# A change to a kernel

A Trainium2 kernel in Tile for eight cores. Each change is traced through the code before it is run; then its result is given, and at the end why.

## The inputs

From the reference program:

~~~python
D_MODEL = 1024
BATCH = 1
SEQ = 512
DEPTH = 1
HEAD_DIM = 64
A_HEADS = 8
A_KV_HEADS = 2
A_WINDOW = 128
B_HEADS = 8
B_KV_GROUPS = 2
CMP_BLOCK = 32
CMP_STRIDE = 16
CMP_HIDDEN = 256
SLC_BLOCK = 64
SLC_TOPK = 16
NSA_WINDOW = 512
NUM_BUCKETS = 32
MAX_DISTANCE = 128
D_FF = 2816
CONV_WIDTH = 3
Q_BLOCK = 128
EPS = 1e-6
NEG = -1e30
BIG = 1e30
A_Q_DIM = A_HEADS * HEAD_DIM
A_KV_DIM = A_KV_HEADS * HEAD_DIM
B_Q_DIM = B_HEADS * HEAD_DIM
B_KV_DIM = B_KV_GROUPS * HEAD_DIM
B_GATE_DIM = 3 * B_HEADS
IN_SPLITS = (A_Q_DIM, A_KV_DIM, A_KV_DIM, B_Q_DIM, B_KV_DIM, B_KV_DIM, B_KV_DIM, B_KV_DIM, B_KV_DIM, B_KV_DIM, B_GATE_DIM, D_MODEL, D_MODEL)
IN_DIM = sum(IN_SPLITS)
IN_OFFSETS = tuple(int(o) for o in np.cumsum(IN_SPLITS)[:-1])
kernel_name = 'hybrid_swa_nsa_convffn'
_drawn_inputs = setup_float32
def setup_float32(seed: int = 0) -> dict:
    key = jax.random.key(0)
    ks = jax.random.split(key, 20)
    f32 = jnp.float32
    def nrm(k, shape, scale):
        return jax.random.normal(k, shape, f32) * scale
    L, D = DEPTH, D_MODEL
    cmp_in = CMP_BLOCK * HEAD_DIM
    return {
        'x': nrm(ks[0], (BATCH, SEQ, D), 1.0),
        'norm_mix': 1.0 + nrm(ks[1], (L, D), 0.02),
        'w_in': nrm(ks[2], (L, D, IN_DIM), D ** -0.5),
        'attn_sinks': nrm(ks[3], (L, A_HEADS), 0.5),
        'cmp_pos_k': nrm(ks[4], (L, CMP_BLOCK, HEAD_DIM), 0.1),
        'cmp_w1_k': nrm(ks[5], (L, cmp_in, CMP_HIDDEN), cmp_in ** -0.5),
        'cmp_w2_k': nrm(ks[6], (L, CMP_HIDDEN, HEAD_DIM), CMP_HIDDEN ** -0.5),
        'cmp_pos_v': nrm(ks[7], (L, CMP_BLOCK, HEAD_DIM), 0.1),
        'cmp_w1_v': nrm(ks[8], (L, cmp_in, CMP_HIDDEN), cmp_in ** -0.5),
        'cmp_w2_v': nrm(ks[9], (L, CMP_HIDDEN, HEAD_DIM), CMP_HIDDEN ** -0.5),
        'w_up_a': nrm(ks[10], (L, A_Q_DIM, D), A_Q_DIM ** -0.5),
        'w_up_b': nrm(ks[11], (L, B_Q_DIM, D), B_Q_DIM ** -0.5),
        'w_out': nrm(ks[12], (L, D, D), D ** -0.5),
        'norm_ffn': 1.0 + nrm(ks[13], (L, D), 0.02),
        'w_ffn_in': nrm(ks[14], (L, D, 2 * D_FF), D ** -0.5),
        'conv_w': nrm(ks[15], (L, CONV_WIDTH, 2 * D_FF), CONV_WIDTH ** -0.5),
        'conv_b': nrm(ks[16], (L, 2 * D_FF), 0.01),
        'w_ffn_out': nrm(ks[17], (L, D_FF, D), D_FF ** -0.5),
        'rel_bias_table': nrm(ks[18], (NUM_BUCKETS, A_HEADS + B_HEADS), 0.5),
        'norm_final': 1.0 + nrm(ks[19], (D,), 0.02),
    }
def setup_float32(seed=0):
    import zlib
    import numpy as np
    out = dict(_drawn_inputs(seed))
    spreads = {}
    factors = {'norm_mix': 8.0,
     'attn_sinks': 51.86,
     'cmp_pos_k': 8.0,
     'cmp_pos_v': 10.525,
     'norm_ffn': 3.65,
     'conv_b': 7.658,
     'norm_final': 8.065}
    for name, (base, spread) in spreads.items():
        noise = np.random.default_rng([zlib.crc32(name.encode()), seed]).standard_normal(out[name].shape)
        drawn = base * np.exp(spread * noise) if base else spread * noise
        out[name] = __import__('jax').numpy.asarray(drawn.astype(out[name].dtype))
    for name, factor in factors.items():
        out[name] = (out[name] * factor).astype(out[name].dtype)
    return out
def setup_inputs():
    return {k: jnp.asarray(v).astype(jnp.bfloat16) for k, v in setup_float32(0).items()}
~~~

## The kernel

This version passes the check below. Parts that the changes do not touch are left out, as marked.

~~~python
import dataclasses
import math
import numpy as np
import ml_dtypes
from concourse import bass, mybir
AF = mybir.ActivationFunctionType
ALU = mybir.AluOpType
AX = mybir.AxisListType
BF = mybir.dt.bfloat16
F32 = mybir.dt.float32
HF = mybir.dt.float16
I32 = mybir.dt.int32
NEGV = -1e30
EPS = 1e-6
def input_shard_spec():
    eight = ("core_a", "core_b", "hbm")
    return {"w_ffn_out": (None, eight, None)}
def _bucket(d):
    d = np.maximum(d, 0)
    large = 16 + (np.log(np.maximum(d, 1).astype(np.float32) / np.float32(16)) / np.float32(math.log(8.0)) * np.float32(16)).astype(np.int32)
    return np.where(d < 16, d, np.minimum(large, 31))
def _constants():
# ... lines 23 to 30 left out
    cb = np.concatenate([eye, anti, anti31, sel4], axis=1).astype(bf)
# ... lines 32 to 34 left out
    oh = np.zeros((33, 2048), np.float32)
    def put(col, dist, ok):
        if ok:
            oh[int(_bucket(np.array(dist))), col] = 1.0
        else:
            oh[32, col] = 1.0
# ... lines 41 to 48 left out
    def __init__(self, tc, engine):
        self._tc, self._engine = tc, engine
    def __getattr__(self, name):
        call = getattr(self._engine, name)
        def pinned(*args, **kwargs):
            return self._tc.keep_in_program_order(call(*args, **kwargs))
        return pinned
def kernel(tc, ins, outs):
    nc = tc.nc
    cb_np, cf_np, oh_np = _constants()
    cb_d = nc.inline_tensor(cb_np, "const_cb")
    cf_d = nc.inline_tensor(cf_np, "const_cf")
    oh_d = nc.inline_tensor(oh_np, "const_oh")
    scr = nc.dram_tensor("scr_bias", [2, 2048], BF)
    xscr = nc.dram_tensor("scr_x2", [64, 1024], F32)
    ds = bass.ds
    ACT, DVE, PE, SP, POOL = (_InOrder(tc, e) for e in (nc.scalar, nc.vector, nc.tensor, nc.sync, nc.gpsimd))
    x = ins["x"][0]
    w_in = ins["w_in"][0].rearrange("(k p) n -> p k n", p=128)
    with (
        tc.sbuf_pool(name="c", bufs=1) as cp,
        tc.sbuf_pool(name="w", bufs=2) as wp,
        tc.sbuf_pool(name="w4", bufs=4) as wp4,
        tc.sbuf_pool(name="w3", bufs=3) as wp3,
        tc.psum_pool(name="mm", bufs=4) as pmm,
        tc.psum_pool(name="pt", bufs=2) as ppt,
        tc.psum_pool(name="py", bufs=1) as ppy,
        tc.psum_pool(name="sm", bufs=1) as psm,
    ):
        every1 = cp.tile([128, 8, 512], HF, name="every1")
        gall = cp.tile([128, 8, 128], BF, name="gall")
        hidall = cp.tile([128, 8, 32], HF, name="hidall")
        yall = cp.tile([128, 8, 64], BF, name="yall")
        h2all = [cp.tile([128, 8, 8, 32], BF, name=f"h2all{h}") for h in range(2)]
        rsall = [cp.tile([128, 8, 256], BF, name=f"rsall{h}") for h in range(2)]
        ogall = [cp.tile([128, 8, 256], BF, name=f"ogall{h}") for h in range(2)]
        shared = [every1[:], gall[:], hidall[:], yall[:]] + [t[:] for t in h2all + rsall + ogall]
        zero = cp.tile([128, 512], BF, name="zero")
        DVE.memset(zero[:], 0.0)
        psw = psm.tile([128, 512], F32, name="sm")
        for i in range(6):
            PE.matmul(psw[:], lhsT=zero[:, 0:128], rhs=zero[:], start=True, stop=True)
        cb = cp.tile([128, 416], BF, name="cb")
        ACT.dma_start(out=cb[:, 0:128], in_=cb_d[:, 0:128])
        ident, anti, anti31, sel4 = cb[:, 0:128], cb[:, 128:256], cb[:, 256:288], cb[:, 288:416]
        xt = [cp.tile([128, 1024], BF, name=f"xt{t}") for t in range(4)]
        for t in range(4):
            SP.dma_start(out=xt[t][:], in_=x[128 * t:128 * t + 128, :])
        par = cp.tile([8, 2, 128], BF, name="par")
        ACT.dma_start(out=par[:, 0, :], in_=ins["norm_mix"][0].rearrange("(k p) -> k p", p=128))
        oh = cp.tile([33, 2048], BF, name="oh")
        ACT.dma_start(out=oh[:], in_=oh_d[:, :])
        dummy = cp.tile([128, 2], F32, name="dummy")
        DVE.memset(dummy[:], 0.0)
        tab = cp.tile([33, 2], BF, name="tab")
        DVE.memset(tab[32:33, :], NEGV)
        rowmask = cp.tile([128, 1], F32, name="rowmask")
        DVE.memset(rowmask[:], 1.0)
        DVE.memset(rowmask[0:31, :], 0.0)
        ACT.activation(dummy[:, 1:2], dummy[:, 0:1], AF.Exp)
        half = cp.tile([128, 1], F32, name="half")
        POOL.memset(half[:], -0.5)
        pid = nc.partition_id()
        g = pid // 4
        j = pid % 4
        off = 512 + 64 * g + 256 * j + 512 * ((j + 3) // 4)
        swap = 128 * (j // 2)
        with nc.allow_non_contiguous_dma(reason="bias columns"):
            SP.dma_start(out=tab[0:32, :].unsqueeze(2), in_=ins["rel_bias_table"].rearrange("r (a c) -> r a c", a=2)[:, :, ds(pid, 1)])
        wkv = cp.tile([128, 8, 128], BF, name="wkv")
        SP.dma_start(out=wkv[:, :, 0:64], in_=w_in[:, :, ds(off + swap, 64)])
        SP.dma_start(out=wkv[:, :, 64:128], in_=w_in[:, :, ds(off + 128 - swap, 64)])
        wq = cp.tile([128, 8, 128], BF, name="wq")
        SP.dma_start(out=wq[:, :, 0:64], in_=w_in[:, :, ds(64 * pid, 64)])
        SP.dma_start(out=wq[:, :, 64:128], in_=w_in[:, :, ds(768 + 64 * pid, 64)])
        wgab = cp.tile([128, 8, 256], BF, name="wgab")
        wg = cp.tile([128, 8, 4], BF, name="wg")
        with nc.allow_non_contiguous_dma(reason="three columns"):
            SP.dma_start(out=wg[:, :, 0:3], in_=w_in[:, :, ds(2048 + 3 * pid, 3)])
        pos = cp.tile([32, 128], BF, name="pos")
        SP.dma_start(out=pos[:, 0:64], in_=ins["cmp_pos_k"][0])
        SP.dma_start(out=pos[:, 64:128], in_=ins["cmp_pos_v"][0])
        w1 = cp.tile([128, 32, 64], BF, name="w1")
        w2 = cp.tile([128, 4, 64], BF, name="w2")
        w1d = {}
        for i, s in enumerate("kv"):
            sl = slice(64 * i, 64 * i + 64)
            w1d[i] = dict(out=w1[sl], in_=ins["cmp_w1_" + s][0].rearrange("(p d) h -> d p h", d=64)[:, :, ds(64 * j, 64)])
        SP.dma_start(out=cb[:, 128:416], in_=cb_d[:, 128:416])
        SP.dma_start(**w1d[0])
        ssq = cp.tile([128, 4], F32, name="ssq")
        rstd = cp.tile([128, 4], F32, name="rstd")
        hT = cp.tile([128, 8, 512], HF, name="hT")
        gcol = cp.tile([128, 16], F32, name="gcol")
        gbc = cp.tile([128, 8, 128], BF, name="gbc")
        identf = cp.tile([128, 128], F32, name="identf")
        ident16 = cp.tile([128, 128], HF, name="ident16")
        rbc = cp.tile([128, 512], F32, name="rbc")
        psr = psw
        DVE.tensor_copy(identf[:], ident)
        DVE.tensor_copy(ident16[:], ident)
        def spread_rstd(t):
            PE.matmul(psr[:, 128 * t:128 * t + 128], lhsT=rstd[:, t:t + 1].to_broadcast([128, 128]), rhs=identf[:], start=True, stop=True)
        def gcols(o):
            ps = ppt.tile([128, 1024], BF, name="pst")
            PE.transpose(ps[:, 0:8], par[:, o // 8, :], ident[0:8, 0:8])
            if o:
                DVE.tensor_copy(gcol[:, o:o + 8], ps[:, 0:8])
            else:
                DVE.tensor_copy(gbc[:], ps[:, 0:8].unsqueeze(2).to_broadcast([128, 8, 128]))
        gcols(0)
        for t in range(4):
            junk = wp.tile([128, 1024], BF, name="junk")
            ACT.activation(junk[:], xt[t][:], AF.Square, accum_out=ssq[:, t:t + 1])
            POOL.tensor_scalar(rstd[:, t:t + 1], ssq[:, t:t + 1], 1.0 / 1024, EPS, ALU.mult, ALU.add)
            POOL.tensor_tensor(rstd[:, t:t + 1], rstd[:, t:t + 1], half[:], ALU.pow)
            ps = pmm.tile([128, 1024], BF, name="ps")
            for k in range(8):
                PE.transpose(ps[:, 128 * k:128 * k + 128], xt[t][:, 128 * k:128 * k + 128], ident)
            DVE.tensor_tensor(hT[:, :, 128 * t:128 * t + 128], ps[:].rearrange("p (k t) -> p k t", k=8), gbc[:], ALU.mult)
        psb = ppt.tile([128, 512], F32, name="pst")
        for i in range(16):
            PE.matmul(psb[:, 0:32].rearrange("p (h i) -> p i h", h=2)[:, i, :], lhsT=oh[:, 128 * i:128 * i + 128], rhs=tab[:], start=True, stop=True)
        brT = cp.tile([128, 32], BF, name="brT")
        DVE.tensor_copy(brT[:], psb[:, 0:32])
        brow = cp.tile([32, 128], BF, name="brow")
        psbr = ppt.tile([128, 1024], BF, name="pst")
        spread_rstd(0)
        spread_rstd(1)
        with tc.collective(replica_groups=[list(range(8))], shared_outs=shared, sems=13) as cc:
            S = cc.sems
            psk = pmm.tile([128, 512], F32, name="ps")
            mykv = cp.tile([128, 512], HF, name="mykv")
            def kv_mm(t):
                q = slice(128 * t, 128 * t + 128)
                for k in range(8):
                    PE.matmul(psk[:, q], lhsT=wkv[:, k, :], rhs=hT[:, k, q], start=k == 0, stop=k == 7)
# ... lines 186 to 192 left out
            kv_mm(2)
            DVE.tensor_tensor(mykv[:, 0:384], psk[:, 0:384], rbc[:, 0:384], ALU.mult)
            spread_rstd(3)
            ACT.copy(rbc[:, 384:512], psr[:, 384:512])
            kv_mm(3)
            DVE.tensor_tensor(mykv[:, 384:512], psk[:, 384:512], rbc[:, 384:512], ALU.mult)
            inc = cc.remote_dma_broadcast_einops(every1[:], mykv[:], remote_sem=S[0], repeat="R p f -> S p R f")
            cc.wait_inc(S[0], inc, acquire=[every1[:]])
            psq = pmm.tile([128, 512], F32, name="ps")
            for k in range(8):
                PE.matmul(psq[:], lhsT=wq[:, k, :], rhs=hT[:, k, :], start=k == 0, stop=k == 7)
            qT = cp.tile([128, 512], HF, name="qT")
            DVE.scalar_tensor_tensor(qT[:], psq[:], 0.125, rbc[:], ALU.mult, ALU.mult)
            wup = cp.tile([128, 8, 1024], BF, name="wup")
            wout = cp.tile([128, 8, 1024], BF, name="wout")
            wfi = cp.tile([128, 8, 704], BF, name="wfi")
            wfo = cp.tile([128, 3, 1024], BF, name="wfo")
            cf = cp.tile([128, 256], F32, name="cf")
            c64, c4 = cf[:, 0:128], cf[:, 128:256]
            cw = cp.tile([4, 704], BF, name="cw")
            nf4 = cp.tile([4, 256], BF, name="nf4")
            xown = cp.tile([128, 512], BF, name="xown")
            wo = ins["w_out"][0].rearrange("(k p) n -> p k n", p=128)
            wf = ins["w_ffn_in"][0].rearrange("(k p) n -> p k n", p=128)
            wfod = ins["w_ffn_out"][0]
            def hold(dst, src):
                DVE.tensor_copy(dst, src)
            kr = cp.tile([128, 2, 16, 32], HF, name="kr")
            ps = ppt.tile([128, 1024], BF, name="pst")
            PE.transpose(ps[:, 0:32], pos[:], ident[0:32, 0:32])
            DVE.tensor_copy(kr[:, :, :, 31], ps[:, 0:32].rearrange("p (h r) -> p h r", h=2))
            biasB = cp.tile([128, 512], BF, name="biasB")
            biasA = cp.tile([128, 257], BF, name="biasA")
            biasC = cp.tile([31, 512], BF, name="biasC")
            base = scr[:, :]
            def over(offset, ap):
                return bass.AP(tensor=base.tensor, offset=offset, ap=ap)
            SP.dma_start(out=biasA[:, 0:256], in_=over(640, [[1, 128], [1, 256]]))
            with nc.allow_non_contiguous_dma(reason="sink column"):
                SP.dma_start(out=biasA[:, 256:257], in_=ins["attn_sinks"][0:1, ds(pid, 1)].to_broadcast([128, 1]))
            SP.dma_start(out=biasB[:], in_=over(2048, [[1, 128], [1, 512]]))
            SP.dma_start(out=biasC[:], in_=over(2048 + 1024, [[16, 31], [1, 512]]))
            hold(w1[64:65, 0, 0:1], mykv[64:65, 0:1])
            SP.dma_start(**w1d[1])
            hold(wgab[0:1, 0, 0:1], mykv[0:1, 0:1])
            SP.dma_start(out=wgab[:, :, 0:128], in_=w_in[:, :, ds(2072 + 128 * pid, 128)])
            hold(wgab[0:1, 0, 128:129], mykv[0:1, 0:1])
            SP.dma_start(out=wgab[:, :, 128:256], in_=w_in[:, :, ds(3096 + 128 * pid, 128)])
            for i, s in enumerate("kv"):
                sl = slice(64 * i, 64 * i + 64)
                SP.dma_start(out=w2[sl], in_=ins["cmp_w2_" + s][0].rearrange("(j h) d -> h j d", h=64))
            SP.dma_start(out=cf[:], in_=cf_d[:, :])
            SP.dma_start(out=par[:, 1, :], in_=ins["norm_ffn"][0].rearrange("(k p) -> k p", p=128))
            wua = ins["w_up_a"][0].rearrange("(r d) n -> d r n", d=64)
            wub = ins["w_up_b"][0].rearrange("(r d) n -> d r n", d=64)
            SP.dma_start(out=wup[0:64], in_=wua)
            gmine = cp.tile([128, 2, 512], BF, name="gmine")
            gst = {}
            def finish_gate(a):
                gt = wp.tile([128, 512], F32, name="gt")
                DVE.tensor_tensor(gt[:], gst[a][:], rbc[:], ALU.mult)
                ACT.activation(gmine[:, a, :], gt[:], AF.Tanh, scale=0.5)
            def keep_warm(n):
                psw = psm.tile([128, 512], F32, name="sm")
                for _ in range(n):
                    PE.matmul(psw[:, 0:256], lhsT=zero[:, 0:128], rhs=zero[:, 0:256], start=True, stop=True)
            gate = cp.tile([128, 4, 3], F32, name="gate")
            psn = pmm.tile([128, 512], F32, name="ps")
            for t in range(4):
                for k in range(8):
                    PE.matmul(psn[:, 4 * t:4 * t + 3], lhsT=hT[:, k, 128 * t:128 * t + 128], rhs=wg[:, k, 0:3], start=k == 0, stop=k == 7)
            DVE.tensor_tensor(gate[:], psn[:, 0:16].rearrange("p (t c) -> p t c", c=4)[:, :, 0:3],
                              rstd[:].unsqueeze(2).to_broadcast([128, 4, 3]), ALU.mult)
            ACT.activation(gate[:], gate[:], AF.Tanh, scale=0.5)
            DVE.tensor_scalar(gate[:], gate[:], 0.5, 0.5, ALU.mult, ALU.add)
            DVE.tensor_tensor(gate[:, 0, 0:1], gate[:, 0, 0:1], rowmask, ALU.mult)
            keep_warm(14)
            kv = cp.tile([128, 4, 512], HF, name="kv")
            DVE.tensor_copy(kv[:, 0:1], every1[:, ds(4 * g, 1), :])
            DVE.tensor_copy(kv[:, 2:4], every1[:, ds(4 * g + 2, 2), :])
            kin = every1[:, ds(4 * g + 1, 1), :].rearrange("p o (i r) -> p (o r) i", r=16)
            for h in range(2):
                POOL.tensor_copy(kr[:, h, :, 0:31], kin[:, :, h:h + 31])
            V = cp.tile([128, 12, 64], HF, name="V")
            def make_v(sl, slots, b0):
                ps = ppt.tile([128, 1024], HF, name="pst")
                n = 4 * len(slots)
                for i in range(n):
                    t = i % 4
                    PE.transpose(ps[:, 64 * i:64 * i + 64], kv[sl, slots[i // 4], 128 * t:128 * t + 128], ident16[sl, sl])
                ACT.copy(V[:, b0:b0 + n, :], ps[:, 0:64 * n].rearrange("p (a d) -> p a d", d=64))
            nmax = cp.tile([128, 4, 4], F32, name="nmax")
            sums = cp.tile([128, 4, 4], F32, name="sums")
            rs = cp.tile([128, 4, 4], F32, name="rs")
            yps = ppy.tile([128, 512], F32, name="py")
# ... lines 288 to 290 left out
            def stage_s(i):
                sps = pmm.tile([128, 512], F32, name="ps")
                pr = wp4.tile([128, 512], HF, name="pr")
                parts, o = [], 0
                for b, qt in steps[i]:
                    q = slice(128 * qt, 128 * qt + 128)
                    if b == 0:
                        k0 = max(qt - 1, 0)
                        nb = qt + 1 - k0
                        n = 128 * nb + 1
                        PE.matmul(sps[:, n - 1:n], lhsT=anti, rhs=biasA[:, 256:257], start=True, stop=True)
                        PE.matmul(sps[:, 0:n - 1], lhsT=anti, rhs=biasA[:, 257 - n:256], start=True, stop=False)
                        rows, slot = slice(0, 64), 0
                    else:
                        k0 = 0
                        nb = qt + 1
                        n = 128 * nb
                        PE.matmul(sps[:, o:o + n], lhsT=anti, rhs=biasB[:, 512 - n:512], start=True, stop=False)
                        rows, slot = slice(64, 128), 1 + b
                    PE.matmul(sps[:, o:o + 128 * nb], lhsT=qT[rows, q], rhs=kv[rows, slot, 128 * k0:128 * (k0 + nb)], start=False, stop=True)
                    parts.append((b, qt, k0, nb, o, n))
                    o += n
                for b, qt, k0, nb, o, n in parts:
                    DVE.tensor_reduce(nmax[:, b, qt:qt + 1], sps[:, o:o + n], axis=AX.X, op=ALU.max, negate=True)
                    ACT.activation(pr[:, o:o + n], sps[:, o:o + n], AF.Exp, bias=nmax[:, b, qt:qt + 1], accum_out=sums[:, b, qt:qt + 1])
                st[i] = (parts, pr)
            def stage_n(i):
                parts, pr = st[i]
                for b, qt, k0, nb, o, n in parts:
                    DVE.reciprocal(rs[:, b, qt:qt + 1], sums[:, b, qt:qt + 1])
                for b, qt, k0, nb, o, n in parts:
                    w = 128 * nb
                    if b == 0:
                        DVE.tensor_scalar(pr[:, 0:w], pr[:, 0:w], rs[:, 0, qt:qt + 1], None, ALU.mult)
                    else:
                        DVE.tensor_scalar(pr[:, o:o + w], pr[:, o:o + w], rs[:, b, qt:qt + 1], gate[:, qt, b:b + 1], ALU.mult, ALU.mult)
            def stage_t(i):
                parts, pr = st[i]
                w = sum(128 * p[3] for p in parts)
                pst = ppt.tile([128, 1024], HF, name="pst")
                for o in range(0, w, 128):
                    PE.transpose(pst[:, o:o + 128], pr[:, o:o + 128], ident16[:])
                prT = wp4.tile([128, 512], HF, name="prT")
                if i % 2:
                    ACT.copy(prT[:, 0:w], pst[:, 0:w])
                else:
                    DVE.tensor_copy(prT[:, 0:w], pst[:, 0:w])
                st[i] = (parts, prT)
            def stage_v(i):
                parts, prT = st[i]
                for b, qt, k0, nb, o, n in parts:
                    y = yps[0:64, 128 * qt:128 * qt + 128] if b == 0 else yps[64:128, 128 * qt:128 * qt + 128]
                    for c in range(nb):
                        PE.matmul(y, lhsT=V[:, 4 * b + k0 + c, :], rhs=prT[:, o + 128 * c:o + 128 * c + 128],
                                  start=c == 0 and (b == 0 or (b, qt) == first_b), stop=c == nb - 1 and (b == 0 or (b, qt) == last_b))
            hs = {}
            def hid_mm(p0, p1):
                if p0 == 0:
                    hs["p"] = pmm.tile([128, 512], F32, name="ps")
                psh = hs["p"]
                for p in range(p0, p1):
                    for i in range(2):
                        sl = slice(64 * i, 64 * i + 64)
                        PE.matmul(psh[sl, 0:32], lhsT=w1[sl, p, :], rhs=kr[sl, p // 16, p % 16, :], start=p == 0, stop=p == 31)
            hx = cp.tile([128, 32], F32, name="hx")
            hy = cp.tile([128, 32], F32, name="hy")
            hb = cp.tile([128, 1], F32, name="hb")
            hid = cp.tile([128, 32], HF, name="hid")
            def hid_a():
                DVE.tensor_copy(hb[:], hs["p"][:, 31:32])
                DVE.tensor_scalar(hx[:], hs["p"][:, 0:32], hb[:], None, ALU.add)
                POOL.tensor_tensor(hy[:], hx[:], hx[:], ALU.mult)
                POOL.tensor_scalar(hy[:], hy[:], 0.044715, 1.0, ALU.mult, ALU.add)
                POOL.tensor_tensor(hy[:], hy[:], hx[:], ALU.mult)
            def hid_b():
                ACT.activation(hy[:], hy[:], AF.Tanh, scale=math.sqrt(2 / math.pi))
            def hid_c():
                DVE.scalar_tensor_tensor(hid[:], hy[:], 1.0, hx[:], ALU.add, ALU.mult)
                inc = cc.remote_dma_broadcast_einops(hidall[:], hid[:], remote_sem=S[2], repeat="R p f -> S p R f")
                cc.wait_inc(S[2], inc, acquire=[hidall[:]])
                hold(wup[64:65, 0, 0:1], hid[64:65, 0:1])
                SP.dma_start(out=wup[64:128], in_=wub)
                SP.dma_start(out=cw[0:3, :].rearrange("p (u c) -> p u c", u=2), in_=ins["conv_w"][0].rearrange("p (u c) -> p u c", u=2)[:, :, ds(352 * pid, 352)])
                SP.dma_start(out=cw[3:4, :].rearrange("p (u c) -> p u c", u=2), in_=ins["conv_b"][0:1].rearrange("p (u c) -> p u c", u=2)[:, :, ds(352 * pid, 352)])
                SP.dma_start(out=nf4[:], in_=ins["norm_final"].rearrange("(k p) -> k p", p=256))
                for hf in range(2):
                    for H in range(2):
                        SP.dma_start(out=xown[64 * hf + 32 * H:64 * hf + 32 * H + 32, :], in_=x[ds(256 * H + 32 * pid, 32), 512 * hf:512 * hf + 512])
                SP.dma_start(out=wout[:, 0:3, :], in_=wo[:, 0:3, :])
                SP.dma_start(out=wout[:, 3:6, :], in_=wo[:, 3:6, :])
            def gate_mm(a, k0, k1):
                if k0 == 0:
                    gst[a] = pmm.tile([128, 512], F32, name="ps")
                for k in range(k0, k1):
                    PE.matmul(gst[a][:], lhsT=wgab[:, k, 128 * a:128 * a + 128], rhs=hT[:, k, :], start=k == 0, stop=k == 7)
            def gate_send():
                inc = cc.remote_dma_broadcast_einops(
                    gall[:], gmine[:].rearrange("p a t -> p (a t)"), remote_sem=S[1],
                    rearrange="R p (q S f) -> S p R (q f)", sizes={"f": 32, "q": 4})
                cc.wait_inc(S[1], inc, acquire=[gall[:]])
            hsel = cp.tile([128, 4, 32], HF, name="hsel")
            kc = cp.tile([128, 32], HF, name="kc")
            vc = cp.tile([32, 64], HF, name="vc")
            lcs = cp.tile([128, 4, 31], F32, name="lcs")
            pc = cp.tile([128, 4, 31], HF, name="pc")
            pcT = cp.tile([32, 512], HF, name="pcT")
            def cmp_h():
                DVE.tensor_copy(hsel[:], hidall[:, ds(4 * g, 4), :])
            def cmp_kv():
                psc = pmm.tile([128, 512], F32, name="ps")
                for jj in range(4):
                    PE.matmul(psc[64:128, 0:31], lhsT=w2[0:64, jj, :], rhs=hsel[0:64, jj, 0:31], start=jj == 0, stop=jj == 3)
                ACT.mul(kc[64:128, 0:31], psc[64:128, 0:31], 0.5)
                psv = pmm.tile([128, 512], F32, name="ps")
                for jj in range(4):
                    PE.matmul(psv[0:31, 0:64], lhsT=hsel[64:128, jj, 0:31], rhs=w2[64:128, jj, :], start=jj == 0, stop=jj == 3)
                ACT.mul(vc[0:31, :], psv[0:31, 0:64], 0.5)
            def cmp_s():
                psx = pmm.tile([128, 512], F32, name="ps")
                for qt in range(4):
                    q = slice(128 * qt, 128 * qt + 128)
                    PE.matmul(psx[:, 32 * qt:32 * qt + 31], lhsT=biasC[:, q], rhs=anti31[0:31, 0:31], start=True, stop=False)
                    PE.matmul(psx[:, 32 * qt:32 * qt + 31], lhsT=qT[64:128, q], rhs=kc[64:128, 0:31], start=False, stop=True)
                lc = psx[:, 0:128].rearrange("p (t c) -> p t c", c=32)[:, :, 0:31]
                DVE.tensor_reduce(nmax[:, 3, :], lc, axis=AX.X, op=ALU.max, negate=True)
                DVE.tensor_tensor(lcs[:], lc, nmax[:, 3, :].unsqueeze(2).to_broadcast([128, 4, 31]), ALU.add)
                ACT.activation(pc[:], lcs[:], AF.Exp)
            def cmp_d():
                DVE.tensor_reduce(sums[:, 3, :], pc[:], axis=AX.X, op=ALU.add)
                DVE.reciprocal(rs[:, 3, :], sums[:, 3, :])
                DVE.tensor_tensor(rs[:, 3, :], rs[:, 3, :], gate[:, :, 0], ALU.mult)
                DVE.tensor_tensor(pc[:], pc[:], rs[:, 3, :].unsqueeze(2).to_broadcast([128, 4, 31]), ALU.mult)
            def cmp_t():
                pst = ppt.tile([128, 1024], HF, name="pst")
                for qt in range(4):
                    PE.transpose(pst[0:31, 128 * qt:128 * qt + 128], pc[:, qt, :], ident16[:])
                ACT.copy(pcT[0:31, :], pst[0:31, 0:512])
            def cmp_v():
                for qt in range(4):
                    PE.matmul(yps[64:128, 128 * qt:128 * qt + 128], lhsT=vc[0:31, :], rhs=pcT[0:31, 128 * qt:128 * qt + 128], start=False, stop=False)
            plan = {
                0: [lambda: make_v(slice(64, 128), (0,), 0)],
                1: [lambda: make_v(slice(0, 64), (2, 3), 4)],
                3: [lambda: hid_mm(0, 16)],
                4: [lambda: hid_mm(16, 24)],
                5: [lambda: hid_mm(24, 32), hid_a, lambda: gate_mm(0, 0, 2)],
                6: [hid_b, lambda: gate_mm(0, 2, 5)],
                7: [hid_c, lambda: gate_mm(0, 5, 8), lambda: gcols(8)],
                8: [lambda: finish_gate(0), lambda: gate_mm(1, 0, 4)],
                9: [cmp_h, cmp_kv, lambda: gate_mm(1, 4, 8)],
                10: [cmp_s],
                11: [cmp_d],
                12: [cmp_t, cmp_v],
            }
            ns = len(steps)
            for i in range(ns + 3):
                if i < ns:
                    stage_s(i)
                if 0 <= i - 1 < ns:
                    stage_n(i - 1)
                if 0 <= i - 2 < ns:
                    stage_t(i - 2)
                if i == ns + 2:
                    for f in plan[i]:
                        f()
                if 0 <= i - 3 < ns:
                    stage_v(i - 3)
                if i < ns + 2:
                    for f in plan.get(i, []):
                        f()
            dummy2 = cp.tile([128, 1], F32, name="dummy2")
            yT = cp.tile([128, 512], BF, name="yT")
            DVE.tensor_copy(yT[:, 0:256], yps[:, 0:256])
            ACT.copy(yT[:, 256:512], yps[:, 256:512])
            inc = cc.remote_dma_broadcast_einops(
                yall[:], yT[:], remote_sem=S[3], rearrange="R p (H S f) -> S p R (H f)", sizes={"f": 32, "H": 2})
            cc.wait_inc(S[3], inc, acquire=[yall[:]])
            finish_gate(1)
            gate_send()
            hold(wout[0:1, 6, 0:1], gmine[0:1, 1, 0:1])
            SP.dma_start(out=wout[:, 6:8, :], in_=wo[:, 6:8, :])
            SP.dma_start(out=wfi[:, :, 0:352], in_=wf[:, :, ds(352 * pid, 352)])
            SP.dma_start(out=wfi[:, :, 352:704], in_=wf[:, :, ds(2816 + 352 * pid, 352)])
            SP.dma_start(out=wfo[:, 0:2, :], in_=wfod[0:256, :].rearrange("(c p) n -> p c n", p=128))
            SP.dma_start(out=wfo[0:96, 2, :], in_=wfod[256:352, :])
            ACT.activation(dummy2[:], yT[:, 511:512], AF.Silu)
            ps = ppt.tile([128, 1024], BF, name="pst")
            cts = [(0, 128), (128, 128), (256, 96), (352, 128), (480, 128), (608, 96)]
            ccol = cp.tile([128, 6, 4], F32, name="ccol")
            DVE.memset(ccol[:], 0.0)
            for i, (o, n) in enumerate(cts):
                PE.transpose(ps[0:n, 4 * i:4 * i + 4], cw[:, o:o + n], ident[0:4, 0:4])
            for i0 in (0, 3):
                DVE.tensor_copy(ccol[:, i0:i0 + 2, :], ps[:, 4 * i0:4 * i0 + 8].rearrange("p (a b) -> p a b", b=4))
                DVE.tensor_copy(ccol[0:96, i0 + 2, :], ps[0:96, 4 * i0 + 8:4 * i0 + 12])
            psf = psm.tile([128, 512], F32, name="sm")
            PE.matmul(psf[:, 0:256], lhsT=sel4[0:4, :], rhs=nf4[:], start=True, stop=True)
            gfin = cp.tile([128, 256], F32, name="gfin")
            DVE.tensor_copy(gfin[:], psf[:, 0:256])
            keep_warm(4)
            mt = cp.tile([128, 8, 64], BF, name="mt")
            ma = wp.tile([128, 512], F32, name="gt")[:].rearrange("p (c t) -> p c t", c=8)
            mb = wp.tile([128, 512], F32, name="gt")[:].rearrange("p (c t) -> p c t", c=8)
            po = ppy.tile([128, 512], F32, name="py")
            for c0_, c1_ in ((0, 4), (4, 7), (7, 8)):
                pu = [pmm.tile([128, 512], F32, name="ps") for _ in range(2)]
# ... lines 497 to 508 left out
            x2 = cp.tile([128, 512], F32, name="x2")
            DVE.scalar_tensor_tensor(x2[:], po[:], 0.5, xown[:], ALU.mult, ALU.add)
            def row_sum(src, name):
                junk = wp.tile([128, 1024], BF, name="junk")
                s1 = cp.tile([128, 1], F32, name=name + "a")
                ACT.activation(junk[:, 0:src.shape[-1]], src, AF.Square, accum_out=s1[:])
                return s1
            def row_rstd(s1, cmat, name):
                pn = ppy.tile([128, 512], F32, name="py")
                PE.matmul(pn[:, 0:1], lhsT=cmat, rhs=s1[:], start=True, stop=True)
                s2 = cp.tile([128, 1], F32, name=name + "b")
                DVE.tensor_scalar(s2[:], pn[:, 0:1], EPS, None, ALU.add)
                s3 = cp.tile([128, 1], F32, name=name + "c")
                POOL.tensor_tensor(s3[:], s2[:], half[:], ALU.pow)
                return s3
# ... lines 524 to 526 left out
            h2 = cp.tile([128, 512], BF, name="h2")
            DVE.tensor_scalar(h2[:], x2[:], r2[:], None, ALU.mult)
            pst = ppt.tile([128, 1024], BF, name="pst")
# ... lines 530 to 532 left out
            for H in range(2):
                h2s = cp.tile([128, 8, 32], BF, name=f"h2s{H}")
# ... lines 535 to 542 left out
            x2r = cp.tile([128, 2, 256], F32, name="x2r")
            xb = xscr[:, :]
            SP.dma_start(out=x2r[:], in_=bass.AP(tensor=xb.tensor, offset=0, ap=[[256, 128], [32768, 2], [1, 256]]))
            ug = cp.tile([128, 6, 514], BF, name="ug")
            DVE.memset(ug[:, :, 0:2], 0.0)
            z = cp.tile([128, 3, 2, 256], BF, name="z")
            cs = {}
            def unit_in(c, u):
                i = 3 * u + c
                o, n = cts[i]
                pf = pmm.tile([128, 512], F32, name="ps")
# ... lines 554 to 556 left out
                c0 = wp3.tile([128, 512], F32, name="c0")
# ... lines 558 to 562 left out
            def unit_z(c):
                n = cts[c][1]
                sg = wp.tile([128, 512], F32, name="sg")
                ACT.activation(sg[0:n], cs[c, 1][0:n], AF.Silu)
                DVE.tensor_tensor(z[0:n, c].rearrange("p t (a f) -> p a t f", f=16),
                                  cs[c, 0][0:n].rearrange("p (a t f) -> p a t f", t=2, f=16),
                                  sg[0:n].rearrange("p (a t f) -> p a t f", t=2, f=16), ALU.mult)
            po_ = {}
            def out_mm(r, chunks):
                H, tt = r // 2, r % 2
                for hf in range(2):
                    if 0 in chunks:
                        po_[r, hf] = ppt.tile([128, 512], F32, name="pst") if r == 2 else pmm.tile([128, 512], F32, name="ps")
                    for c in chunks:
                        n = cts[c][1]
                        PE.matmul(po_[r, hf][:], lhsT=z[0:n, c, tt, 128 * H:128 * H + 128], rhs=wfo[0:n, c, 512 * hf:512 * hf + 512], start=c == 0, stop=c == 2)
            def out_send(r):
                H, tt = r // 2, r % 2
                fo = wp.tile([128, 1024], BF, name="fo")
                DVE.tensor_copy(fo[:, 0:512], po_[r, 0][:])
                ACT.copy(fo[:, 512:1024], po_[r, 1][:])
                dst = rsall[H][64 * tt:64 * tt + 64, :, :]
                inc = cc.remote_dma_broadcast_einops(
                    dst, fo[:], remote_sem=S[6 + r], rearrange="R (S f) (ch c) -> S (f ch) R c", sizes={"ch": 4, "S": 8})
                cc.wait_inc(S[6 + r], inc, acquire=[dst])
            x3, fs = {}, {}
            def fin_a(H, t0, t1):
                sl = slice(64 * t0, 64 * t1)
                red = psm.tile([128, 512], F32, name="sm")
                for R in range(8):
                    PE.matmul(red[sl, 0:256], lhsT=ident[sl, sl], rhs=rsall[H][sl, R, :], start=R == 0, stop=R == 7)
                v = cp.tile([128, 256], F32, name=f"x3{H}{t0}")
                DVE.tensor_tensor(v[sl, :], red[sl, 0:256], x2r[sl, H, :], ALU.add)
                s1 = cp.tile([128, 1], F32, name=f"f{H}{t0}a")
                junk = wp.tile([128, 1024], BF, name="junk")
                ACT.activation(junk[sl, 0:256], v[sl, :], AF.Square, accum_out=s1[sl, :])
                x3[H, t0], fs[H, t0] = v, s1
            def fin_b(H, t0, t1, sem):
                sl = slice(64 * t0, 64 * t1)
                pn = ppy.tile([128, 512], F32, name="py")
                PE.matmul(pn[sl, 0:1], lhsT=c4[sl, sl], rhs=fs[H, t0][sl, :], start=True, stop=True)
                s2 = cp.tile([128, 1], F32, name=f"f{H}{t0}b")
                DVE.tensor_scalar(s2[sl, :], pn[sl, 0:1], EPS, None, ALU.add)
                s3 = cp.tile([128, 1], F32, name=f"f{H}{t0}c")
                POOL.tensor_tensor(s3[sl, :], s2[sl, :], half[sl, :], ALU.pow)
                og = wp.tile([128, 256], BF, name="og")
                DVE.scalar_tensor_tensor(og[sl, :], x3[H, t0][sl, :], s3[sl, :], gfin[sl, :], ALU.mult, ALU.mult)
                inc = cc.remote_dma_broadcast_einops(ogall[H][sl, :, :], og[sl, :], remote_sem=S[sem], repeat="R p c -> S p R c")
                cc.wait_inc(S[sem], inc, acquire=[ogall[H][sl, :, :]])
                dst = outs[0][0].rearrange("(H s f) d -> H s (f d)", H=2, s=8)[H].rearrange("s (p c) -> p s c", c=256)
                SP.dma_start(out=dst[sl, :, :], in_=ogall[H][sl, :, :])
# ... lines 614 to 636 left out
~~~

## The check

Each version is built for the chip and then run in the instruction-level simulator with its race detector on. The run must end, and the outputs must be finite and agree with the reference within bounds. A version can fail by a data race, a semaphore race, a deadlock, NaN or inf, wrong values, a read of memory that it has not written, or a refusal by the build. The simulator fills memory that was never written with NaN and refuses most reads of bytes that still belong to an earlier tile. Tile gives a tile its slot at its first write; tiles of one tag take their slots in the order in which the code first writes them, while other ready work may be reordered; a deadlock over slots is found when the kernel is built.

## Change 1, to the kernel above

~~~diff
--- before.py
+++ after.py
@@ -89,23 +89,23 @@
         for i in range(6):
             PE.matmul(psw[:], lhsT=zero[:, 0:128], rhs=zero[:], start=True, stop=True)
         cb = cp.tile([128, 416], BF, name="cb")
-        ACT.dma_start(out=cb[:, 0:128], in_=cb_d[:, 0:128])
         ident, anti, anti31, sel4 = cb[:, 0:128], cb[:, 128:256], cb[:, 256:288], cb[:, 288:416]
         xt = [cp.tile([128, 1024], BF, name=f"xt{t}") for t in range(4)]
-        for t in range(4):
-            SP.dma_start(out=xt[t][:], in_=x[128 * t:128 * t + 128, :])
         par = cp.tile([8, 2, 128], BF, name="par")
-        ACT.dma_start(out=par[:, 0, :], in_=ins["norm_mix"][0].rearrange("(k p) -> k p", p=128))
         oh = cp.tile([33, 2048], BF, name="oh")
-        ACT.dma_start(out=oh[:], in_=oh_d[:, :])
         dummy = cp.tile([128, 2], F32, name="dummy")
         DVE.memset(dummy[:], 0.0)
+        ACT.activation(dummy[:, 1:2], dummy[:, 0:1], AF.Exp)
+        POOL.dma_start(out=cb[:, 0:128], in_=cb_d[:, 0:128])
+        POOL.dma_start(out=par[:, 0, :], in_=ins["norm_mix"][0].rearrange("(k p) -> k p", p=128))
+        for t, q in enumerate((SP, SP, ACT, ACT)):
+            q.dma_start(out=xt[t][:], in_=x[128 * t:128 * t + 128, :])
+        ACT.dma_start(out=oh[:], in_=oh_d[:, :])
         tab = cp.tile([33, 2], BF, name="tab")
         DVE.memset(tab[32:33, :], NEGV)
         rowmask = cp.tile([128, 1], F32, name="rowmask")
         DVE.memset(rowmask[:], 1.0)
         DVE.memset(rowmask[0:31, :], 0.0)
-        ACT.activation(dummy[:, 1:2], dummy[:, 0:1], AF.Exp)
         half = cp.tile([128, 1], F32, name="half")
         POOL.memset(half[:], -0.5)
         pid = nc.partition_id()
@@ -113,29 +113,29 @@
         j = pid % 4
         off = 512 + 64 * g + 256 * j + 512 * ((j + 3) // 4)
         swap = 128 * (j // 2)
-        with nc.allow_non_contiguous_dma(reason="bias columns"):
-            SP.dma_start(out=tab[0:32, :].unsqueeze(2), in_=ins["rel_bias_table"].rearrange("r (a c) -> r a c", a=2)[:, :, ds(pid, 1)])
         wkv = cp.tile([128, 8, 128], BF, name="wkv")
         SP.dma_start(out=wkv[:, :, 0:64], in_=w_in[:, :, ds(off + swap, 64)])
         SP.dma_start(out=wkv[:, :, 64:128], in_=w_in[:, :, ds(off + 128 - swap, 64)])
+        with nc.allow_non_contiguous_dma(reason="bias columns"):
+            SP.dma_start(out=tab[0:32, :].unsqueeze(2), in_=ins["rel_bias_table"].rearrange("r (a c) -> r a c", a=2)[:, :, ds(pid, 1)])
         wq = cp.tile([128, 8, 128], BF, name="wq")
         SP.dma_start(out=wq[:, :, 0:64], in_=w_in[:, :, ds(64 * pid, 64)])
         SP.dma_start(out=wq[:, :, 64:128], in_=w_in[:, :, ds(768 + 64 * pid, 64)])
-        wgab = cp.tile([128, 8, 256], BF, name="wgab")
         wg = cp.tile([128, 8, 4], BF, name="wg")
         with nc.allow_non_contiguous_dma(reason="three columns"):
             SP.dma_start(out=wg[:, :, 0:3], in_=w_in[:, :, ds(2048 + 3 * pid, 3)])
         pos = cp.tile([32, 128], BF, name="pos")
         SP.dma_start(out=pos[:, 0:64], in_=ins["cmp_pos_k"][0])
         SP.dma_start(out=pos[:, 64:128], in_=ins["cmp_pos_v"][0])
-        w1 = cp.tile([128, 32, 64], BF, name="w1")
+        SP.dma_start(out=cb[:, 128:416], in_=cb_d[:, 128:416])
+        wgab = cp.tile([128, 8, 256], BF, name="wgab")
+        SP.dma_start(out=wgab[:, :, 0:128], in_=w_in[:, :, ds(2072 + 128 * pid, 128)])
+        w1 = cp.tile([128, 16, 2, 64], BF, name="w1")
         w2 = cp.tile([128, 4, 64], BF, name="w2")
         w1d = {}
         for i, s in enumerate("kv"):
             sl = slice(64 * i, 64 * i + 64)
-            w1d[i] = dict(out=w1[sl], in_=ins["cmp_w1_" + s][0].rearrange("(p d) h -> d p h", d=64)[:, :, ds(64 * j, 64)])
-        SP.dma_start(out=cb[:, 128:416], in_=cb_d[:, 128:416])
-        SP.dma_start(**w1d[0])
+            w1d[i] = [dict(out=w1[sl, :, h, :], in_=ins["cmp_w1_" + s][0].rearrange("(h r d) c -> h d r c", d=64, r=16)[h, :, :, ds(64 * j, 64)]) for h in range(2)]
         ssq = cp.tile([128, 4], F32, name="ssq")
         rstd = cp.tile([128, 4], F32, name="rstd")
         hT = cp.tile([128, 8, 512], HF, name="hT")
@@ -217,10 +217,10 @@
             wfod = ins["w_ffn_out"][0]
             def hold(dst, src):
                 DVE.tensor_copy(dst, src)
-            kr = cp.tile([128, 2, 16, 32], HF, name="kr")
+            kr = cp.tile([128, 16, 34], HF, name="kr")
             ps = ppt.tile([128, 1024], BF, name="pst")
             PE.transpose(ps[:, 0:32], pos[:], ident[0:32, 0:32])
-            DVE.tensor_copy(kr[:, :, :, 31], ps[:, 0:32].rearrange("p (h r) -> p h r", h=2))
+            DVE.tensor_copy(kr[:, :, 32:34], ps[:, 0:32].rearrange("p (h r) -> p r h", h=2))
             biasB = cp.tile([128, 512], BF, name="biasB")
             biasA = cp.tile([128, 257], BF, name="biasA")
             biasC = cp.tile([31, 512], BF, name="biasC")
@@ -232,10 +232,9 @@
                 SP.dma_start(out=biasA[:, 256:257], in_=ins["attn_sinks"][0:1, ds(pid, 1)].to_broadcast([128, 1]))
             SP.dma_start(out=biasB[:], in_=over(2048, [[1, 128], [1, 512]]))
             SP.dma_start(out=biasC[:], in_=over(2048 + 1024, [[16, 31], [1, 512]]))
-            hold(w1[64:65, 0, 0:1], mykv[64:65, 0:1])
-            SP.dma_start(**w1d[1])
-            hold(wgab[0:1, 0, 0:1], mykv[0:1, 0:1])
-            SP.dma_start(out=wgab[:, :, 0:128], in_=w_in[:, :, ds(2072 + 128 * pid, 128)])
+            hold(w1[:, 0, :, 0:1], mykv[:, 0:2].unsqueeze(2))
+            for d in w1d[0] + w1d[1]:
+                SP.dma_start(**d)
             hold(wgab[0:1, 0, 128:129], mykv[0:1, 0:1])
             SP.dma_start(out=wgab[:, :, 128:256], in_=w_in[:, :, ds(3096 + 128 * pid, 128)])
             for i, s in enumerate("kv"):
@@ -248,6 +247,11 @@
             SP.dma_start(out=wup[0:64], in_=wua)
             gmine = cp.tile([128, 2, 512], BF, name="gmine")
             gst = {}
+            def gate_mm(a, k0, k1):
+                if k0 == 0:
+                    gst[a] = pmm.tile([128, 512], F32, name="ps")
+                for k in range(k0, k1):
+                    PE.matmul(gst[a][:], lhsT=wgab[:, k, 128 * a:128 * a + 128], rhs=hT[:, k, :], start=k == 0, stop=k == 7)
             def finish_gate(a):
                 gt = wp.tile([128, 512], F32, name="gt")
                 DVE.tensor_tensor(gt[:], gst[a][:], rbc[:], ALU.mult)
@@ -266,13 +270,12 @@
             ACT.activation(gate[:], gate[:], AF.Tanh, scale=0.5)
             DVE.tensor_scalar(gate[:], gate[:], 0.5, 0.5, ALU.mult, ALU.add)
             DVE.tensor_tensor(gate[:, 0, 0:1], gate[:, 0, 0:1], rowmask, ALU.mult)
-            keep_warm(14)
+            gate_mm(0, 0, 5)
             kv = cp.tile([128, 4, 512], HF, name="kv")
             DVE.tensor_copy(kv[:, 0:1], every1[:, ds(4 * g, 1), :])
             DVE.tensor_copy(kv[:, 2:4], every1[:, ds(4 * g + 2, 2), :])
             kin = every1[:, ds(4 * g + 1, 1), :].rearrange("p o (i r) -> p (o r) i", r=16)
-            for h in range(2):
-                POOL.tensor_copy(kr[:, h, :, 0:31], kin[:, :, h:h + 31])
+            POOL.tensor_copy(kr[:, :, 0:32], kin)
             V = cp.tile([128, 12, 64], HF, name="V")
             def make_v(sl, slots, b0):
                 ps = ppt.tile([128, 1024], HF, name="pst")
@@ -344,21 +347,28 @@
                         PE.matmul(y, lhsT=V[:, 4 * b + k0 + c, :], rhs=prT[:, o + 128 * c:o + 128 * c + 128],
                                   start=c == 0 and (b == 0 or (b, qt) == first_b), stop=c == nb - 1 and (b == 0 or (b, qt) == last_b))
             hs = {}
-            def hid_mm(p0, p1):
-                if p0 == 0:
-                    hs["p"] = pmm.tile([128, 512], F32, name="ps")
-                psh = hs["p"]
-                for p in range(p0, p1):
-                    for i in range(2):
-                        sl = slice(64 * i, 64 * i + 64)
-                        PE.matmul(psh[sl, 0:32], lhsT=w1[sl, p, :], rhs=kr[sl, p // 16, p % 16, :], start=p == 0, stop=p == 31)
             hx = cp.tile([128, 32], F32, name="hx")
             hy = cp.tile([128, 32], F32, name="hy")
             hb = cp.tile([128, 1], F32, name="hb")
+            ha = cp.tile([128, 2, 34], F32, name="ha")
             hid = cp.tile([128, 32], HF, name="hid")
+            def hid_mm():
+                hs["p"] = psh = pmm.tile([128, 512], F32, name="ps")
+                for i in range(2):
+                    sl = slice(64 * i, 64 * i + 64)
+                    for r in range(16):
+                        PE.matmul(psh[:, 64 * i:64 * i + 34], lhsT=w1[sl, r].rearrange("p h c -> p (h c)"), rhs=kr[sl, r, :], start=r == 0, stop=r == 15)
+            def hid_e():
+                DVE.tensor_copy(ha[:], hs["p"][:, 0:128].rearrange("p (i c) -> p i c", i=2)[:, :, 0:34])
+            def hid_sum():
+                psh = hs["p"]
+                for i in range(2):
+                    sl = slice(64 * i, 64 * i + 64)
+                    for h in range(2):
+                        PE.matmul(psh[sl, 128:161], lhsT=identf[:, 64 * h:64 * h + 64], rhs=ha[:, i, h:h + 33], start=h == 0, stop=h == 1)
             def hid_a():
-                DVE.tensor_copy(hb[:], hs["p"][:, 31:32])
-                DVE.tensor_scalar(hx[:], hs["p"][:, 0:32], hb[:], None, ALU.add)
+                DVE.tensor_copy(hb[:], hs["p"][:, 160:161])
+                DVE.tensor_scalar(hx[:], hs["p"][:, 128:160], hb[:], None, ALU.add)
                 POOL.tensor_tensor(hy[:], hx[:], hx[:], ALU.mult)
                 POOL.tensor_scalar(hy[:], hy[:], 0.044715, 1.0, ALU.mult, ALU.add)
                 POOL.tensor_tensor(hy[:], hy[:], hx[:], ALU.mult)
@@ -378,11 +388,6 @@
                         SP.dma_start(out=xown[64 * hf + 32 * H:64 * hf + 32 * H + 32, :], in_=x[ds(256 * H + 32 * pid, 32), 512 * hf:512 * hf + 512])
                 SP.dma_start(out=wout[:, 0:3, :], in_=wo[:, 0:3, :])
                 SP.dma_start(out=wout[:, 3:6, :], in_=wo[:, 3:6, :])
-            def gate_mm(a, k0, k1):
-                if k0 == 0:
-                    gst[a] = pmm.tile([128, 512], F32, name="ps")
-                for k in range(k0, k1):
-                    PE.matmul(gst[a][:], lhsT=wgab[:, k, 128 * a:128 * a + 128], rhs=hT[:, k, :], start=k == 0, stop=k == 7)
             def gate_send():
                 inc = cc.remote_dma_broadcast_einops(
                     gall[:], gmine[:].rearrange("p a t -> p (a t)"), remote_sem=S[1],
@@ -428,36 +433,40 @@
             def cmp_v():
                 for qt in range(4):
                     PE.matmul(yps[64:128, 128 * qt:128 * qt + 128], lhsT=vc[0:31, :], rhs=pcT[0:31, 128 * qt:128 * qt + 128], start=False, stop=False)
+            pre = {
+                4: [hid_e],
+                5: [hid_a],
+                6: [hid_c],
+                8: [cmp_h],
+            }
             plan = {
                 0: [lambda: make_v(slice(64, 128), (0,), 0)],
-                1: [lambda: make_v(slice(0, 64), (2, 3), 4)],
-                3: [lambda: hid_mm(0, 16)],
-                4: [lambda: hid_mm(16, 24)],
-                5: [lambda: hid_mm(24, 32), hid_a, lambda: gate_mm(0, 0, 2)],
-                6: [hid_b, lambda: gate_mm(0, 2, 5)],
-                7: [hid_c, lambda: gate_mm(0, 5, 8), lambda: gcols(8)],
-                8: [lambda: finish_gate(0), lambda: gate_mm(1, 0, 4)],
-                9: [cmp_h, cmp_kv, lambda: gate_mm(1, 4, 8)],
-                10: [cmp_s],
-                11: [cmp_d],
-                12: [cmp_t, cmp_v],
+                1: [lambda: make_v(slice(0, 64), (2, 3), 4), lambda: gate_mm(0, 5, 8)],
+                2: [lambda: finish_gate(0)],
+                3: [hid_mm],
+                4: [hid_sum],
+                5: [hid_b, lambda: gate_mm(1, 0, 2)],
+                6: [lambda: gate_mm(1, 2, 5)],
+                7: [lambda: gate_mm(1, 5, 8), lambda: gcols(8)],
+                8: [cmp_kv, lambda: finish_gate(1)],
+                9: [cmp_s, gate_send],
+                10: [cmp_d],
+                11: [cmp_t, cmp_v],
             }
             ns = len(steps)
             for i in range(ns + 3):
+                for f in pre.get(i, []):
+                    f()
                 if i < ns:
                     stage_s(i)
                 if 0 <= i - 1 < ns:
                     stage_n(i - 1)
                 if 0 <= i - 2 < ns:
                     stage_t(i - 2)
-                if i == ns + 2:
-                    for f in plan[i]:
-                        f()
                 if 0 <= i - 3 < ns:
                     stage_v(i - 3)
-                if i < ns + 2:
-                    for f in plan.get(i, []):
-                        f()
+                for f in plan.get(i, []):
+                    f()
             dummy2 = cp.tile([128, 1], F32, name="dummy2")
             yT = cp.tile([128, 512], BF, name="yT")
             DVE.tensor_copy(yT[:, 0:256], yps[:, 0:256])
@@ -465,9 +474,7 @@
             inc = cc.remote_dma_broadcast_einops(
                 yall[:], yT[:], remote_sem=S[3], rearrange="R p (H S f) -> S p R (H f)", sizes={"f": 32, "H": 2})
             cc.wait_inc(S[3], inc, acquire=[yall[:]])
-            finish_gate(1)
-            gate_send()
-            hold(wout[0:1, 6, 0:1], gmine[0:1, 1, 0:1])
+            hold(wout[0:1, 6, 0:1], yT[0:1, 0:1])
             SP.dma_start(out=wout[:, 6:8, :], in_=wo[:, 6:8, :])
             SP.dma_start(out=wfi[:, :, 0:352], in_=wf[:, :, ds(352 * pid, 352)])
             SP.dma_start(out=wfi[:, :, 352:704], in_=wf[:, :, ds(2816 + 352 * pid, 352)])
~~~

### Trace

1. Hunks in order.
   - Startup DMAs move: `cb[:, 0:128]` and `par[:, 0, :]` to POOL, `xt` split over SP and ACT, the Exp warm-up earlier.
   - The `tab` DMA follows `wkv`. `wgab[:, :, 0:128]` loads early. `w1` becomes [128,16,2,64], loaded by four DMAs.
   - `kr` becomes [128,16,34], with position columns 32:34.
   - One `hold` covers `w1`, and the `wgab` first-half hold goes.
   - `gate_mm` is defined earlier, and `gate_mm(0, 0, 5)` replaces `keep_warm(14)`. One POOL copy fills `kr`.
   - `hid_mm` is rewritten, with new `hid_e`, `hid_sum` and `ha`. `hid_a` reads columns 128:161 of the same bank.
   - `pre` and `plan` are rescheduled; the second gate and S[1] go before the S[3] send.
   - The `wout` hold now reads `yT`.

2. Startup. Are `ident`, `par` and `xt` written before use? The POOL DMAs precede `DVE.tensor_copy(identf[:], ident)` and `gcols(0)`; the four `xt` DMAs precede the Square loop. None casts (all BF to BF) and none transposes, so any of these queues is legal. `tab[0:32]` is loaded before the `psb` matmuls, and row 32 by the memset. Each DMA is traced as the writer of its tile, so the reader waits on its completion.

3. `w1` layout. The source has 2048 rows, split `(h r d)` as 2·16·64. For h=1, r=3, d=5 the row is 1024+192+5, which the old `(p d)` split also gives for p=19. Destination `w1[sl, :, h, :]` is [64,16,64] and the source slice is [64,16,64]. `hold(w1[:, 0, :, 0:1], mykv[:, 0:2].unsqueeze(2))` is [128,2,1] on both sides. It touches all four DMA destinations, so each DMA follows it and overwrites its elements.

4. `kr`. `kin` is [128,16,32] from 512 = 32·16, matching `kr[:, :, 0:32]`. Columns 32 and 33 come from `ps[:, 0:32]` viewed `p r h`, so h=0 goes to 32 and h=1 to 33. All 34 columns are written before `hid_mm` at trip 3. POOL touches only SBUF, and the PSUM read is on DVE.

5. `hid_mm` arithmetic. For i=0, r=0: `lhsT=w1[0:64, 0]` flattened to [64,128], `rhs=kr[0:64, 0, :]` of [64,34], output `psh[:, 0:34]`. Output row 64h+c is half h of hidden unit c. For i=1 the operands start at partition 64 and the output is `psh[:, 64:98]`. Each group has start at r=0 and stop at r=15. The i=1 start clears the bits of the whole bank, but the i=0 group has ended by then, so no partial sum is lost.

6. Does `hid_sum` add the right windows? `ha[:, i, h:h+33]` with `identf[:, 64 * h:64 * h + 64]` gives, in column n, half 0 of window n plus half 1 of window n+1. Column 32 takes kr columns 32 and 33, the two position halves; it lands at 160, which `hid_a` reads as `hb`. Column 31 mixes window 31 with a position column: finite, and consumers take 0:31. Operands are F32 on both sides with K=128; partitions 0:64 and 64:128 receive separate groups. The values are right.

7. Can two writes in `hid_mm` meet in one bank? The old version wrote `psh[sl, 0:32]` from rows `sl`: rows 0–63 to partitions 0–63, rows 64–127 to partitions 64–127, so the quadrants were disjoint. The new version writes `psh[:, 64 * i:64 * i + 34]`, all 128 partitions, from both halves of the array. PE order around the seam is (i=0, r=15): rows 0–63, bank of `psh`, columns 0:34, all four quadrants; then (i=1, r=0): rows 64–127, same bank, columns 64:98, same four quadrants. Nothing stands between them.

8. What orders those two? Both are PE matmuls into one tile, so only queue order holds; no semaphore wait is generated for such a pair. The Trainium skill on PSUM says different row tiles may not access the same bank at once, that software must synchronise them, and that two writes from different row tiles of one tiling mode into one bank × quadrant raise a collision. Disjoint columns do not help. Its TensorE page says matmuls on distinct row groups run concurrently, starting about 4 ns apart. Both here are K=64, M=128, one tiling mode. With N=34 and at least 4 fp32 columns, this is the size range reported to collide. The suspicion stands.

9. Do other printed matmuls show the same pair? In `stage_s` each call takes its own `ps` tile, and no call mixes a part with rows 0:64 and a part with rows 64:128. `cmp_kv` uses separate `psc` and `psv`. `cmp_s` does alternate K=31 at row 0 with K=64 at row 64 in `psx`, but those have different tile heights, so they are not two row tiles of one mode. The new seam is therefore unlike each printed neighbour. The up projection's matmuls are left out.

10. PSUM slots, tag `ps`, four buffers. `gst[0]` is first written before trip 0 and read by `finish_gate(0)` at trip 2, while sps0 to sps2 take the other slots. `psh` is written at trip 3 and last read by `hid_a` in `pre[5]`, ahead of sps5. `gst[1]` opens at trip 5 and ends with `finish_gate(1)` at trip 8, after `psc` and `psv`. If `psc` had to wait for that slot, the release needs only the DVE multiply, whose DVE predecessors do not need `psc`. No cycle.

11. Order of the moved calls. `hid_b` (plan 5) follows `hid_a` (pre 5), and `hid_c` is pre 6. `cmp_h` in pre 8 follows the S[2] wait. `gate_send` at plan 9 follows `finish_gate(0)` at 2 and `finish_gate(1)` at 8, so both halves of `gmine` are written. S[1], S[2] and S[3] each keep one send and one wait. `cmp_v` at trip 11 comes before the `stage_v(9)` of trip 12, as earlier. `wgab[:, :, 0:128]` is loaded before `gate_mm(0, 0, 5)`.

12. Weighing. Layout, values, slots and semaphores close. One place does not: the seam inside `hid_mm`, where two row tiles write the same bank and quadrants back to back with only queue order between them. It occurs on every schedule, because PE is kept in program order. The remaining doubt is whether the detector models this PE-against-PE pair. The forecast is a PSUM bank conflict reported as a data race at trip 3.

Verdict before the run: it fails with a data race (chance of passing: 27 in 100).

### Result

The version failed with a data race.

~~~text
concourse.bass_interp.WorkerRaceCondition: Worker process crashed during simulation: 1 (exit code 1), 2 (exit code 1), 3 (exit code 1), 4 (exit code 1), 5 (exit code 1), 6 (exit code 1), 7 (exit code 1), 8 (exit code 1)
Worker 1 raised bass_rust.PsumBankConflict: PSUM bank conflict (core 0): PE WRITE(ps_498) and the earlier PE WRITE(ps_498) both use PSUM bank 3, partitions 0-31, and nothing orders them: the earlier instruction is PE instruction #366 and engine PE is only synchronized with PE instructions through #322. PSUM collision: two Tensor Engine matmuls from different row tiles (stationary operands at SBUF partitions 0 and 64, tiling mode 64x128) write the same PSUM bank quadrant (partitions 0-127 and 0-127) without ordering. The PE array runs different row tiles of one tiling mode concurrently; on trn2 [cut]
Prior Instruction I-514 :  PE Matmult out=[dt.float32@ps_498_set:[[512, 128], [1, 34]]] in=[dt.float16@kr_344_set+510:[[544, 64], [1, 34]], dt.bfloat16@w1_183_set+1920:[[2048, 64], [1, 128]]] start_tensor_calc=False stop_tensor_calc=True tile_size=(64, 128) tile_position=(0, 0) ldweights=False  layer=timed_kernel
Current Instruction I-515 :  PE Matmult out=[dt.float32@ps_498_set+64:[[512, 128], [1, 34]]] in=[dt.float16@kr_344_set+34816:[[544, 64], [1, 34]], dt.bfloat16@w1_183_set+131072:[[2048, 64], [1, 128]]] start_tensor_calc=True stop_tensor_calc=False tile_size=(64, 128) tile_position=(64, 0) ldweights=False  layer=timed_kernel
Prior Instruction Traceback:
File "kernel.py", line 469, in kernel
f()
File "kernel.py", line 360, in hid_mm
PE.matmul(psh[:, 64 * i:64 * i + 34], lhsT=w1[sl, r].rearrange("p h c -> p (h c)"), rhs=kr[sl, r, :], start=r == 0, stop=r == 15)
File "kernel.py", line 54, in pinned
return self._tc.keep_in_program_order(call(*args, **kwargs))
E
~~~

## Trying a fix

Steps 7 and 8 found it. Instruction I-514 is `(i=0, r=15)`, stationary at partition 0; I-515 is `(i=1, r=0)`, at partition 64. Both write `ps_498`, bank 3, mode 64x128; PE is synchronized only through #322, before #366. Each row tile needs its own bank.

~~~diff
--- before.py
+++ after.py
@@ -354,11 +354,13 @@
             hid = cp.tile([128, 32], HF, name="hid")
             def hid_mm():
-                hs["p"] = psh = pmm.tile([128, 512], F32, name="ps")
+                hs["p"] = pmm.tile([128, 512], F32, name="ps")
+                hs["q"] = psm.tile([128, 512], F32, name="sm")
                 for i in range(2):
                     sl = slice(64 * i, 64 * i + 64)
                     for r in range(16):
-                        PE.matmul(psh[:, 64 * i:64 * i + 34], lhsT=w1[sl, r].rearrange("p h c -> p (h c)"), rhs=kr[sl, r, :], start=r == 0, stop=r == 15)
+                        PE.matmul(hs["pq"[i]][:, 0:34], lhsT=w1[sl, r].rearrange("p h c -> p (h c)"), rhs=kr[sl, r, :], start=r == 0, stop=r == 15)
             def hid_e():
-                DVE.tensor_copy(ha[:], hs["p"][:, 0:128].rearrange("p (i c) -> p i c", i=2)[:, :, 0:34])
+                for i in range(2):
+                    DVE.tensor_copy(ha[:, i, :], hs["pq"[i]][:, 0:34])
             def hid_sum():
                 psh = hs["p"]
~~~

The two row tiles now write two live tiles, hence two banks, and `hid_sum` uses all 128 rows after both copies. The `sm` slot is idle between the `rbc` copies and `psf`, and `hid_e` releases it at trip 4, so no cycle over slots appears and the `ps` ring is unchanged. All 68 columns of `ha` are still written. The remaining risk is a fault that the early stop hid, in the rescheduled later trips; it looks small. Chance of passing: 82 in 100.

The patched version passed the check.

The run confirms that the separate bank removes the conflict; the patched version was not run on a chip. The patch cures the fault and takes the `sm` bank and a second DVE copy. The forecast's "after both copies" is false for i=0: those `hid_sum` matmuls wait for the first copy alone. Its idle `sm` slot rests partly on left-out lines. "Each row tile needs its own bank" is stricter than the rule: disjoint quadrants, or a semaphore wait between the two groups, would also keep them apart. No other printed place needs mending.

## Why change 1 failed

The rule, from the message and the Trainium skill's PSUM page: different row tiles of one mode may not write one bank × quadrant without synchronisation. Before the change, `psh[sl, 0:32]` sent the row halves to partitions 0-63 and 64-127, which are different quadrants.

A chip would be exposed too: the skill page measured error 1004 for such pairs at 4 or more fp32 columns. This kernel on a chip is not run.

The trace in hindsight. The forecast was right. Steps 7 and 8 decided it, and they hold. Step 12's doubt, whether the detector models two PE writes against each other, is settled: it does. Step 9 says openly that the up projection's matmuls are left out, and the verdict does not rest on them. The patched version keeps the layout, the schedule and the semaphore plan of steps 3, 6, 10 and 11, and passes; it adds the `sm` slot in `hid_mm` and takes no further `ps` slot.

To carry over. When a change widens a half-height matmul's output from its own partitions to all 128, check whether matmuls of the same tiling mode from the other row half write the same PSUM bank and quadrant with no wait between; separate columns and PE queue order do not keep different row tiles apart.
